# A change to a kernel

A Trainium2 kernel in raw Bass. Each change is traced through the code before it is run; then its result is given, and at the end why.

## The inputs

From the reference program:

~~~python
D_MODEL = 2048
BATCH = 1
SEQ = 2048
DEPTH = 1
CHUNK = 64
MEM_TOKENS = 256
MIX_WIDTH = D_MODEL
A_HEAD_DIM = 64
A_WIDTH = MIX_WIDTH // 2
A_HEADS = A_WIDTH // A_HEAD_DIM
A_KV_HEADS = max(1, A_HEADS // 8)
A_GROUP = A_HEADS // A_KV_HEADS
A_KV_WIDTH = A_KV_HEADS * A_HEAD_DIM
WINDOW = 128
WINDOW_CHUNKS = WINDOW // CHUNK
A_KEYS = WINDOW_CHUNKS * CHUNK
CONV_WIDTH = MIX_WIDTH // 4
CONV_TAPS = 3
MEM_HEADS = 4
MEM_WIDTH = MIX_WIDTH - A_WIDTH - CONV_WIDTH
MEM_HEAD_DIM = MEM_WIDTH // MEM_HEADS
N_BUCKETS = 32
MAX_DISTANCE = WINDOW
EPS = 1e-6
SPLIT_SIZES = (A_WIDTH, A_KV_WIDTH, A_KV_WIDTH, A_WIDTH,
               CONV_WIDTH, CONV_WIDTH, CONV_WIDTH, CONV_WIDTH,
               MEM_WIDTH, MEM_WIDTH)
IN_WIDTH = sum(SPLIT_SIZES)
kernel_name = "hymba_style_swa_sink_shortconv_memxattn_layer"
_drawn_inputs = setup_inputs
def setup_inputs(seed: int = 0) -> dict:
    key = jax.random.key(seed)
    ks = jax.random.split(key, 16)
    f32 = jnp.float32
    x = jax.random.normal(ks[0], (BATCH, SEQ, D_MODEL), f32)
    mem = jax.random.normal(ks[1], (BATCH, MEM_TOKENS, D_MODEL), f32)
    ln_gain = 1.0 + 0.02 * jax.random.normal(ks[2], (DEPTH, D_MODEL), f32)
    w_in = jax.random.normal(ks[3], (DEPTH, D_MODEL, IN_WIDTH), f32) * D_MODEL ** -0.5
    q_norm_a = 1.0 + 0.02 * jax.random.normal(ks[4], (DEPTH, A_HEAD_DIM), f32)
    k_norm_a = 1.0 + 0.02 * jax.random.normal(ks[5], (DEPTH, A_HEAD_DIM), f32)
    sinks = 0.5 * jax.random.normal(ks[6], (DEPTH, A_HEADS), f32)
    conv_w = jax.random.normal(ks[7], (DEPTH, CONV_TAPS, CONV_WIDTH), f32) * CONV_TAPS ** -0.5
    mem_ln_gain = 1.0 + 0.02 * jax.random.normal(ks[8], (DEPTH, D_MODEL), f32)
    w_mem_kv = jax.random.normal(ks[9], (DEPTH, D_MODEL, 2 * MEM_WIDTH), f32) * D_MODEL ** -0.5
    q_norm_m = 1.0 + 0.02 * jax.random.normal(ks[10], (DEPTH, MEM_HEAD_DIM), f32)
    k_norm_m = 1.0 + 0.02 * jax.random.normal(ks[11], (DEPTH, MEM_HEAD_DIM), f32)
    w_out = jax.random.normal(ks[12], (DEPTH, MIX_WIDTH, D_MODEL), f32) * MIX_WIDTH ** -0.5
    rel_bias = 0.5 * jax.random.normal(ks[13], (N_BUCKETS, A_HEADS), f32)
    return {"x": x, "mem": mem, "ln_gain": ln_gain, "w_in": w_in,
            "q_norm_a": q_norm_a, "k_norm_a": k_norm_a, "sinks": sinks, "conv_w": conv_w,
            "mem_ln_gain": mem_ln_gain, "w_mem_kv": w_mem_kv, "q_norm_m": q_norm_m,
            "k_norm_m": k_norm_m, "w_out": w_out, "rel_bias": rel_bias}
def setup_inputs(seed=0):
    import zlib
    import numpy as np
    out = dict(_drawn_inputs(seed))
    spreads = {}
    factors = {'ln_gain': 4.698,
     'q_norm_a': 57.51,
     'k_norm_a': 49.679,
     'sinks': 8.0,
     'mem_ln_gain': 41.3,
     'q_norm_m': 40.006,
     'k_norm_m': 40.375,
     'rel_bias': 8.0}
    for name, (base, spread) in spreads.items():
        noise = np.random.default_rng([zlib.crc32(name.encode()), seed]).standard_normal(out[name].shape)
        drawn = base * np.exp(spread * noise) if base else spread * noise
        out[name] = __import__('jax').numpy.asarray(drawn.astype(out[name].dtype))
    for name, factor in factors.items():
        out[name] = (out[name] * factor).astype(out[name].dtype)
    return out
~~~

## The kernel

This version passes the check below. Parts that the changes do not touch are left out, as marked.

~~~python
import itertools
import math
from contextlib import ExitStack
import numpy as np
import concourse.bass as bass
from concourse import mybir
F32 = mybir.dt.float32
F32R = mybir.dt.float32r
ALU = mybir.AluOpType
ACT = mybir.ActivationFunctionType
AX = mybir.AxisListType
P = 128
# ... lines 13 to 25 left out
TT = TOK // P
# ... lines 27 to 66 left out
CONV_FIRST_AT = 44
EDGES_AT = 8
CONV_UNIT = {45: 0, 47: 1}
CONV_AT = {49: (2, 3)}
LAST_SLOT = {}
_s = 0
for _j, _b in enumerate(BLOCKS):
    _s += KV_SLOTS if _b == "KV" else SB_SLOTS
    LAST_SLOT[_s - 1] = (_j, _b)
FIRST_TURNS = [[]] * 7 + [[0], [1, 2], [3, 4], [5, 6], [7, 8], [9], [10, 11], [12, 13], [14, 15]]
K_TURN_MEM = 12
FIRST_SQUARE_AT = (0, 2, 3, 4, 1, 5)
MEM_SQUARED = 5
FIRST_X_LOAD_AT = {0: 1, 1: 2, 2: 3}
BIAS_OUT_AT = 5
BIAS_IN_AT = 11
BIAS_LOADS = 8
VECS_AT = 1
MEM_PARTS = ((0, 4), (4, 8), (8, 16))
MEM_HIGH_AT = {1: (4, 5), 2: (6,), 3: (7,)}
FIRST_SCALE_AT = {3: (1,), 4: (2, 3)}
MEM_TURN_AT = {0: (2, 3), 1: (4, 5), 3: (6, 7)}
UNIT_TURNS = (3, 7)
ACT_QUADS = (0, 2, 3)
HIGH_QUADS = len(ACT_QUADS)
DVE_LOWS = (0, 3, 4, 5, 6, 7, 8)
LAST_RSQRT = 2 + TT
BIAS_AT = 3
MEM_GAIN, GAIN, TAPS, NORMS, VECS = 0, KT, 2 * KT, 2 * KT + 12, 2 * KT + 16
REL = KEYS + CHUNK - 1
ROW = REL + 1
PRODUCTS = (("A11", "B11"), ("S2", "T2"), ("A12", "B21"), ("S3", "T3"), ("S1", "T1"), ("A22", "T4"),
            ("S4", "B22"))
T_ROW = {"T1": 0, "T3": 1, "T4": 2, "T2": 3}
OPENS = (0, 1, 4)
HALF_K = KT // 2
PRODUCT_SLOTS = 4
PAIR_SLOTS = len(PRODUCTS) * PRODUCT_SLOTS
PAIRS = 8
GATE_COLUMNS = ((G_A, G_A + 512), (G_C, G_M))
OUT_SLOTS = PAIRS * PAIR_SLOTS
COMBINE_AT = {8: 1, 13: 2, 20: 4, 0: 6}
# ... lines 109 to 116 stand in the diff
X_LOAD_AT = {1: 0, 4: 1, 7: 2, 10: 3}
X_SQUARE_AT = {3: 0, 6: 1, 9: 2, 12: 3}
X_RSQRT_AT = {4: 0, 7: 1, 10: 2}
X_RSQRT_LATE_AT = {13: 3}
X_SCALE_AT = {5: 0, 8: 1, 10: 2, 14: 3}
X_FLIP_AT = {5: 0, 8: 1, 10: 2, 14: 3}
X_GAIN_AT = {6: 0, 9: 1, 13: 2, 15: 3}
H_STORE_AT = {7: 0, 10: 1, 15: 2, 16: 3}
H_LOAD_AT = {23: 1, 35: 0, 49: 3}
H_LOAD_POS = {1: 2}
H_SPLIT_AT = {47: (0, 1), 48: (2, 3, 4), 49: (5, 6, 7), 50: (8, 9), 51: (10, 11)}
H_SPLIT_NEXT = {0: (12, 13), 1: (14, 15)}
TOP_LOAD_AT = {35: 0}
TOP_LOAD_LATE = {2: 2, 3: 3}
LAST_LOAD_POS = {51: ("low", 0), 53: ("top", 1), 55: ("low", 2), 57: ("low", 1), 58: ("low", 3)}
HALF_LOAD_AT = {(0, 6): 0, (0, 12): 5, (0, 15): 4, (0, 18): 1, (0, 22): 2, (0, 26): 7, (1, 2): 6,
                (1, 6): 3}
X_HALF_LOAD_AT = {(2, 4): 0, (2, 6): 1, (2, 8): 2, (2, 23): 3, (3, 4): 4, (3, 6): 5, (3, 8): 6,
                  (3, 23): 7}
T_LOAD_AT = {7: 0, 11: 1, 18: 2, 24: 3, 29: 4, 33: 5, 38: 6, 43: 7}
T_SUM_AT = {8: (0, 0), 9: (0, 2), 15: (1, 0), 16: (1, 2), 19: (2, 0), 22: (2, 2), 25: (3, 0), 26: (3, 2),
            30: (4, 0), 31: (4, 2), 34: (5, 0), 35: (5, 2), 39: (6, 0), 40: (6, 2), 44: (7, 0),
            45: (7, 2)}
T_STORE_AT = {10: 0, 17: 1, 23: 2, 28: 3, 32: 4, 36: 5, 41: 6, 47: 7}
ROWS_STORE_AT = {36: 0}
ROWS_STORE_NEXT = {1: (1, 3, 2)}
ROWS_STORE_LATE = {4: 1, 5: 3, 6: 2}
def bucket_one_hot():
    rel = np.arange(REL) - (KEYS - 1)
    half, exact = BUCKETS // 2, BUCKETS // 4
    n = np.abs(rel)
    nf = np.maximum(n, 1).astype(np.float32)
    large = exact + (np.log(nf / np.float32(exact)) / np.float32(math.log(MAX_DISTANCE / exact))
                     * np.float32(half - exact)).astype(np.int32)
    bucket = np.where(rel > 0, half, 0) + np.where(n < exact, n, np.minimum(large, half - 1))
    return (np.arange(BUCKETS)[:, None] == bucket[None, :]).astype(np.float32)
def program(nc, x, mem, ln_gain, w_in, q_norm_a, k_norm_a, sinks, conv_w, mem_ln_gain, w_mem_kv,
            q_norm_m, k_norm_m, w_out, rel_bias, one_hot, gain_rows, bias_rows, q_rows,
            h_rows, half_rows, w_sums, out):
    x, mem, out = x[0], mem[0], out[0]
    w_in, w_mem_kv, w_out = w_in[0], w_mem_kv[0], w_out[0]
    ctx = ExitStack()
    with ctx:
# ... lines 160 to 163 left out
        def sem(name):
            return ctx.enter_context(nc.semaphore(name))
# ... lines 166 to 185 left out
        stage = sb("stage", [P, TT, 512])
# ... lines 187 to 195 left out
        p1 = xt[:, :].rearrange("p (t c) -> p t c", t=TT)
        u2 = nc.alloc_sbuf_tensor_at("u2", [P, TT, 512], F32, offset=vals_at)
        u3 = nc.alloc_sbuf_tensor_at("u3", [P, TT, 512], F32, offset=u3_at)
# ... lines 199 to 291 left out
        k_normed = sem("k_normed")
        k_turned = sem("k_turned")
        k_ready = sem("k_ready")
        mem_ready = sem("mem_ready")
        unmasked = sem("unmasked")
        q_squared = sem("q_squared")
        q_summed = sem("q_summed")
        q_meaned = sem("q_meaned")
        q_rstd = sem("q_rstd")
        scored = sem("scored")
        biased = sem("biased")
        masked = sem("masked")
        maxed = sem("maxed")
        shifted = sem("shifted")
        sink_ready = sem("sink_ready")
        exped = sem("exped")
        denom_ready = sem("denom_ready")
        inverted = sem("inverted")
        probs_ready = sem("probs_ready")
        turned = sem("turned")
        moved = [sem(f"moved{i}") for i in range(2)]
        probs_t_ready = sem("probs_t_ready")
        valued = sem("valued")
        o_ready = sem("o_ready")
        conv_first = sem("conv_first")
        conv_step = sem("conv_step")
        edge_step = sem("edge_step")
        silu_ready = sem("silu_ready")
        mixed = sem("mixed")
        rows_stored = sem("rows_stored")
        half_in = [sem(f"half_in{n}") for n in range(8)]
        x_gained = sem("x_gained")
        h_stored = sem("h_stored")
        h_in = [sem(f"h_in{n}") for n in range(4)]
        top_in = [sem(f"top_in{n}") for n in range(4)]
        low_in = [sem(f"low_in{n}") for n in range(4)]
        t_in = sem("t_in")
        t_step = sem("t_step")
        t_stored = sem("t_stored")
        s2_step = sem("s2_step")
        s_made = sem("s_made")
        a_hi_ready = sem("a_hi_ready")
        a_lo_ready = sem("a_lo_ready")
        p1_kept = sem("p1_kept")
        sums_read = sem("sums_read")
        stage_in = sem("stage_in")
        resid_added = sem("resid_added")
        stored = {c: sem(f"stored_{c}") for c in ("c11", "c12", "c21", "c22")}
        block = ctx.enter_context(nc.Block())
        OUT_DONE = GROUPS * 3 * USES + MEM_DONE
        def lows_of(count):
            return 2 * count - sum(1 for n in DVE_LOWS if n < count)
        def first_low_stands(eng, count):
            eng.wait_ge(lo_ready, lows_of(count) + 1)
        def second_low_stands(eng, count):
            if count in DVE_LOWS:
                eng.wait_ge(dve_low, DVE_LOWS.index(count) + 1)
            else:
                eng.wait_ge(lo_ready, lows_of(count) + 2)
        def product_stands(eng, r, i, t):
            n = r * len(PRODUCTS) + i
            if t < 3:
                eng.wait_ge(dense_done, OUT_DONE + 3 * n + t + 1)
            else:
                eng.wait_ge(half_used, 2 * (OUT_BASE + PRODUCT_SLOTS * (n + 1)))
        def product_banks(r, i):
            one, other = (ps_s, ps_t, ps_z, ps_o), acc
            first = (one, other) if r % 2 == 0 else (other, one)
            return first[i % 2]
        def gating(r):
            return r % 4 < 2
        def nth_pair(r):
            return 2 * (r // 4) + r % 2
        def x_row(rows, k):
            return rows.rearrange("p (x k a) -> p k x a", k=4, a=32)[:, k % 4]
        def tiles4(buf, kq):
            return buf[:, 4 * kq:4 * kq + 4, :].rearrange("p b t -> p (b t)")
        def a_tile(r, which, k):
            if gating(r):
                return x_row(tiles4(x_top if which == "top" else x_low, k // 4), k)
            return (half_top if which == "top" else half_low)[:, k, :].rearrange(
                "p (x a) -> p x a", a=32)
        def in_32s(tile):
            return tile.rearrange("p (x a) -> p x a", a=32)
        def a_source(j, h):
            r, i, s = j // PAIR_SLOTS, j % PAIR_SLOTS // PRODUCT_SLOTS, j % PRODUCT_SLOTS
            k, name = 2 * k_order(r, i)[s] + h, PRODUCTS[i][0]
            if name in ("S3", "S1", "S4"):
                return in_32s(s_sum[:, h, :])
            which, at = {"A11": ("top", k), "A12": ("top", HALF_K + k), "S2": ("low", k),
                         "A22": ("low", HALF_K + k)}[name]
            return a_tile(r, which, at)
# ... lines 384 to 390 left out
        def buffer_free(eng, r, block):
            if r == 0:
                return
            if gating(r - 1):
                eng.wait_ge(mixed, 16 * nth_pair(r - 1) + MIXED_COUNT[block] + 4)
            else:
                eng.wait_ge(stored[block], 16 * nth_pair(r - 1) + 16)
        def reads_of(r):
            return sum(READS_A_PAIR - 4 * gating(n) for n in range(r))
        def reads_in(r, i):
            return 4 * (i - (gating(r) and i > 2))
        def gated_rows(r, block):
            top = block[1] == "1"
            quarter = 2 * (r % 2) + (block[2] == "2")
# ... lines 405 to 410 left out
        def out_block(r, token_half, column_half):
            row, col = (r // 4) * 1024 + 512 * token_half, (r % 2) * 1024 + 512 * column_half
            return slice(row, row + 512), slice(col, col + 512)
# ... lines 414 to 422 left out
        def q_blocks(kind):
            return slice(12, 16) if kind == 2 else slice(4 * kind, 4 * kind + 4)
# ... lines 425 to 428 left out
        def a_query(a, c, p):
            rows = slice(64 * (p // 2), 64 * (p // 2) + 64)
# ... lines 431 to 434 left out
        def h_fetch(eng, group, kq, to, landed):
            eng.dma_start(to.rearrange("p (x y) -> p x y", y=4 * 32),
                          h_rows[group, :, :, P * kq:P * kq + P].rearrange("x p y -> p x y")
                          ).then_inc(landed, 16)
        def regions_scored(eng, g, kq):
            if kq == 0:
                eng.wait_ge(scored, g * UNITS + 8)
            elif kq == 1:
                eng.wait_ge(scored, g * UNITS + LAST_LOCAL + 1)
            elif kq == 2:
# ... lines 445 to 471 left out
        def first_rows(tile):
            if tile < 2:
                return (xt if tile == 0 else stage[:, :, :].rearrange("p a b -> p (a b)"))[:, :] \
# ... lines 475 to 477 left out
        def mem_load(eng, part, tile):
            first, end = MEM_PARTS[part]
            eng.dma_start(first_rows(tile)[:, first:end, :], rows_in(mem, tile)[:, first:end, :]
                          ).then_inc(mem_in[2 * part + tile], 16)
        @block.sync
        def _(sp):
            def weights(slot_mod, count, first, src):
                if not first:
# ... lines 486 to 597 left out
        @block.gpsimd
        def _(pool):
# ... lines 600 to 617 left out
            def query_root(g, kind, part):
                cols = slice(16 * part, 16 * part + 16)
# ... lines 620 to 625 left out
            def t_sum(g, n, first):
                done = 4 * (SB_SLOTS * g + n)
                b11, b12, b21, b22 = (stage[:, c, :] for c in range(4))
                if first == 0:
                    pool.wait_ge(t_in, 32 * (SB_SLOTS * g + n + 1))
                    nc.gpsimd.tensor_tensor(b11, b12, b11, ALU.subtract).then_inc(t_step, 1)
                    nc.gpsimd.tensor_tensor(b12, b22, b12, ALU.subtract).then_inc(t_step, 1)
                else:
                    pool.wait_ge(t_step, done + 2)
                    nc.gpsimd.tensor_tensor(b22, b22, b11, ALU.subtract).then_inc(t_step, 1)
                    pool.wait_ge(t_step, done + 3)
                    nc.gpsimd.tensor_tensor(b21, b21, b22, ALU.subtract).then_inc(t_step, 1)
            def first_root(at):
                tile = FIRST_SQUARE_AT[at]
                rsqrt((mem_scale if tile < 2 else x_scale)[:, tile:tile + 1], x_mean[:, tile:tile + 1], 1,
                      x_meaned, at + 1, x_rstd)
            def x_item(tile):
                rsqrt(x_scale[:, 0:1], x_mean[:, 0:1], 1, x_meaned, tile + 1, x_rstd)
            low(0, 0)
            low(1, 1)
            for s in range(MEM_SLOTS):
                if s == LAST_RSQRT:
                    first_root(s - 1)
                low((s + 2) % 4, s + 2)
                if 0 < s < LAST_RSQRT:
                    first_root(s - 1)
                if s == SB_SLOTS:
                    rsqrt(k_scale[:, :], k_mean[:, :], 8, k_meaned, 1, k_rstd)
            for g in range(GROUPS):
                base = g * GROUP_SLOTS + MEM_SLOTS
                for s in range(GROUP_SLOTS):
                    if s in X_RSQRT_AT:
                        x_item(2 + TT + g * TT + X_RSQRT_AT[s])
                    low((s + 2) % 4, base + s + 2)
                    if g:
                        for k in H_SPLIT_NEXT.get(s, ()):
                            h_low(g - 1, k)
                    if s in X_RSQRT_LATE_AT:
                        x_item(2 + TT + g * TT + X_RSQRT_LATE_AT[s])
                    if g < GROUPS - 1:
                        for k in H_SPLIT_AT.get(s, ()):
                            h_low(g, k)
                    if s == KV_SLOTS:
                        rsqrt(k_scale[:, :], k_mean[:, :], 8, k_meaned, g + 2, k_rstd)
                    for kind, part in RSQRT_AT.get(s, ()):
# ... lines 671 to 681 stand in the diff
                if first == 0:
                    pool.wait_ge(half_in[quarter + 4 * (block[1] == "2")], 16 * (r // 4) + 16)
                for t in range(first, end):
                    pool.wait_ge(silu_ready, 16 * nth_pair(r) + MIXED_COUNT[block] + t + 1)
                    to = rows[:, 4 * quarter + t, :]
                    nc.gpsimd.tensor_tensor(to, gates[:, t, :], to, ALU.mult).then_inc(mixed, 1)
            for j in range(OUT_SLOTS):
                if j + 2 < OUT_SLOTS:
                    low((j + 2) % 4, OUT_BASE + j + 2)
                r, at = j // PAIR_SLOTS, j % PAIR_SLOTS
                if gating(r):
# ... lines 693 to 707 stand in the diff
                mem_load(act, 0, tile)
            for s in (exped, probs_t_ready, o_ready):
                act.sem_inc(s, 1)
            for b in (2, 3):
                act.sem_inc(bank_free[b], MEM_USES)
            def high(slot_mod, count, early_slot=False):
                act.wait_ge(raw_in[slot_mod], (count - slot_mod) * 4 + 16)
                for half in range(2):
                    if not early_slot:
                        act.wait_ge(half_used, 2 * (count - 2) + half + 1)
                    nc.scalar.activation(w_hi[:, 2 * (slot_mod % 2) + half, :],
                                         raw[:, slot_mod, HALF * half:HALF * half + HALF],
                                         ACT.Copy).then_inc(hi_ready, 1)
            def x_load(g, n):
                act.wait_ge(x_flipped, g * TT + max(n - 1, 0) + 1)
                if g == n == 0:
                    act.wait_ge(k_meaned, 1)
                if g and n == 0:
                    act.wait_ge(x_free, 8 + g * KT + 8)
                if n == 1:
                    act.wait_ge(rows_stored, 64 * g)
                row = (g + 1) % GROUPS * TOK + n * P
                act.dma_start(x_bufs[n % 2], x[row:row + P, :]).then_inc(x_in, 16)
            def first_x_load(tile):
                act.dma_start(first_rows(2 + tile), rows_in(x, tile)).then_inc(first_in[tile], 16)
            def first_square(at):
                tile = FIRST_SQUARE_AT[at]
                if tile < 2:
                    for part in range(len(MEM_PARTS)):
                        act.wait_ge(mem_in[2 * part + tile], 16)
                else:
                    act.wait_ge(first_in[tile - 2], 16)
                act.wait_ge(x_squares, at)
                nc.scalar.activation(squares[:, :].rearrange("p (k c) -> p k c", c=P),
                                     first_rows(tile), ACT.Square,
                                     accum_out=x_sq[:, tile:tile + 1]).then_inc(x_squares, 1)
            def x_square(g, n):
                act.wait_ge(x_in, 16 * (TT * g + n) + 16)
                act.wait_ge(x_meaned, 2 + TT + g * TT + n)
                if g:
                    act.wait_ge(x_free, 8 + g * KT + 12)
                nc.scalar.activation(x_scratch, x_bufs[n % 2], ACT.Square,
# ... lines 750 to 803 left out
            def t_load(g, n):
                act.wait_ge(k_turned, g + 3)
                act.wait_ge(t_stored, 16 * (SB_SLOTS * g + n))
                for half in range(2):
# ... lines 808 to 811 left out
                    act.dma_start(stage[:, :, :].rearrange("p (h n) c -> p h n c", h=2)[:, :, half, :],
                                  src[:, col:col + 512].rearrange(
                                      "(h k p) c -> k p h c", h=2, p=P)[n]).then_inc(t_in, 16)
            def t_store(g, n):
                act.wait_ge(t_step, 4 * (SB_SLOTS * g + n + 1))
                act.dma_start(w_sums[g, :, P * n:P * n + P, :].rearrange("s p c -> p s c"),
                              stage[:, :, :]).then_inc(t_stored, 16)
            def values_kv(g, slots):
# ... lines 820 to 824 left out
                for t in range(TT):
                    sums_stand(act, g * DONE + MEM_DONE, t, slots)
                    nc.scalar.activation(stage[:, 2:4, t * P:t * P + P],
# ... lines 828 to 831 left out
                nc.scalar.activation(
                    vals[:, :, :, :, :].rearrange("p (t w) a b c -> p w t a b c", w=2)[:, 1, :, :, 0, :],
                    stage[:, 3, :].rearrange("p (t a c) -> p t a c", t=TT, a=A_KV),
                    ACT.Copy).then_inc(v_hi, 1)
            def evacuate(j, name, g, slots):
# ... lines 837 to 839 left out
                elif name in TOKEN_BLOCKS:
# ... lines 841 to 847 left out
                elif name == "C":
# ... lines 849 to 892 left out
            def attention_out(g, u):
# ... lines 894 to 896 left out
                if kind == "M":
                    to = ungated[:, 12 + 2 * c:14 + 2 * c, :].rearrange(
                        "p b (t i q) -> p b t i q", t=TT, i=4)[:, :, :, a, :]
                    nc.scalar.activation(to, ps_o[:, 0:256].rearrange("p (h t q) -> p h t q", h=2, t=TT),
# ... lines 901 to 918 left out
            for s in range(MEM_SLOTS):
                if s == SB_SLOTS - 1:
                    act.wait_ge(x_rstd, MEM_SQUARED)
                    for m in range(2):
                        act.wait_ge(half_used, 2 * SB_SLOTS) if m else act.wait_ge(dense_done, 1)
                        nc.scalar.activation(stage[:, 2 + m, :], acc[m][:, :], ACT.Copy,
# ... lines 925 to 947 left out
            def a_high(j, h):
# ... lines 949 to 953 left out
                elif name == "S2":
                    act.wait_ge(s2_step, 16 * (r // 2) + 4 * s + h + 3)
                elif gating(r):
# ... lines 957 to 960 left out
                elif name == "A11":
                    act.wait_ge(mixed, 32 * (r // 4) + 16)
                elif name == "A12" and kq == 0:
# ... lines 964 to 1021 left out
            def gate_silu(r, block):
                gp = nth_pair(r)
                if block == "c11":
                    if r == 0:
                        act.wait_ge(half_used, 2 * (OUT_BASE + 2))
                    else:
                        act.wait_ge(mixed, 16 * (gp - 1) + 4)
                        act.wait_ge(resid_added, 12 * 2 * (r // 4))
                for t in range(TT):
                    if block == "c11":
                        product_stands(act, r, 2, t)
                        nc.scalar.activation(stage[:, t, :], product_banks(r, 2)[t][:, :],
                                             ACT.Silu).then_inc(silu_ready, 1)
                    else:
                        i = {"c22": 4, "c21": 5, "c12": 6}[block]
                        act.wait_ge(sums_read, reads_of(r) + reads_in(r, i) - 4 + t + 1)
                        to = {"c22": u3, "c21": p1, "c12": u2}[block][:, t, :]
                        nc.scalar.activation(to, to, ACT.Silu).then_inc(silu_ready, 1)
            def rows_of(dram, r, token_half, column_half):
                rows, cols = out_block(r, token_half, column_half)
                return dram[rows, cols].rearrange("(t p) c -> p t c", p=P)
            for j in range(OUT_SLOTS):
                r, at = j // PAIR_SLOTS, j % PAIR_SLOTS
                n = nth_pair(r)
                if at == 1 and r and not gating(r - 1):
                    act.wait_ge(sums_read, reads_of(r))
                    act.dma_start(rows_of(out, r - 1, 0, 1), u2[:, :, :]).then_inc(stored["c12"], 16)
                if at == LAST_SILU_AT and r and gating(r - 1):
                    gate_silu(r - 1, "c12")
                if at == PRODUCT_SLOTS:
                    buffer_free(act, r, "c21")
                    for t in range(TT):
                        product_stands(act, r, 0, t)
                        nc.scalar.activation(p1[:, t, :], product_banks(r, 0)[t][:, :],
                                             ACT.Copy).then_inc(p1_kept, 1)
                if gating(r) and at in SILU_AT:
                    gate_silu(r, SILU_AT[at])
                if j + 2 < OUT_SLOTS:
                    high((j + 2) % 4, OUT_BASE + j + 2)
                    for h in range(2):
                        a_high(j + 2, h)
                if r == 0:
                    if at in ROWS_STORE_LATE:
                        rows_store(GROUPS - 1, ROWS_STORE_LATE[at])
                    if at in TOP_LOAD_LATE:
                        top_load(act, TOP_LOAD_LATE[at])
                if (r % 4, at) in HALF_LOAD_AT:
                    half_load(r, HALF_LOAD_AT[r % 4, at])
                if (r, at) in X_HALF_LOAD_AT:
                    x_half_load(X_HALF_LOAD_AT[r, at])
                if gating(r):
                    continue
# ... lines 1074 to 1082 stand in the diff
                    act.dma_start(rows_of(out, r, 0, 0), stage[:, :, :]).then_inc(stored["c11"], 16)
# ... lines 1084 to 1092 stand in the diff
                if at == 27:
                    act.wait_ge(sums_read, reads_of(r) + 20)
                    act.dma_start(rows_of(out, r, 1, 0), p1[:, :, :]).then_inc(stored["c21"], 16)
            for t in range(TT):
                act.wait_ge(sums_read, reads_of(PAIRS) - TT + t + 1)
                rows, cols = out_block(PAIRS - 1, 0, 1)
                act.dma_start(out[rows, cols].rearrange("(t p) c -> t p c", p=P)[t], u2[:, t, :]
                              ).then_inc(stored["c12"], 16)
            for c in ("c11", "c21", "c22"):
                act.wait_ge(stored[c], 16 * PAIRS // 2)
            act.wait_ge(stored["c12"], 16 * (PAIRS // 2 - 1 + TT))
        @block.vector
        def _(dve):
            dve.sem_inc(x_flipped, 1)
            nc.vector.memset(keys[:, :, :], 0.0).then_inc(c_dve, 1)
            nc.vector.memset(v_carry[:, :], 0.0).then_inc(c_dve, 1)
            nc.vector.memset(carry[:, :, :], 0.0).then_inc(c_dve, 1)
            nc.vector.memset(prev_mask[:, :], MASKED).then_inc(unmasked, 1)
            dve.wait_ge(c_dve, 3)
            def first_mean(at):
                tile = FIRST_SQUARE_AT[at]
                dve.wait_ge(x_squares, at + 1)
                nc.vector.tensor_scalar(x_mean[:, tile:tile + 1], x_sq[:, tile:tile + 1], 1.0 / D, EPS,
                                        ALU.mult, ALU.add).then_inc(x_meaned, 1)
            def first_scale(at):
                tile = FIRST_SQUARE_AT[at]
                dve.wait_ge(x_rstd, at + 1)
                rows = first_rows(tile)
                nc.vector.tensor_scalar(rows, rows, x_scale[:, tile:tile + 1], None,
                                        ALU.mult).then_inc(x_scaled, 1)
            def first_low(k):
                dve.wait_ge(x_hi, HIGH_QUADS + k + 1)
                nc.vector.scalar_tensor_tensor(
                    out=h_lo[:, k, :], in0=turn_banks[k % 2][:, :], scalar=gain[:, k:k + 1],
                    in1=h_hi[:, k, :].bitcast(F32), op0=ALU.mult,
                    op1=ALU.subtract).then_inc(x_free, 1)
            def mem_low(quad):
                tile, q = quad % 2, quad // 2
                if quad in ACT_QUADS:
                    dve.wait_ge(x_hi, ACT_QUADS.index(quad) + 1)
                else:
                    dve.wait_ge(mem_hi, sum(1 for n in range(quad + 1) if n not in ACT_QUADS))
                for j in range(4):
# ... lines 1136 to 1155 left out
            def x_mean_of(g, n):
                dve.wait_ge(x_squares, 2 + TT + g * TT + n + 1)
                nc.vector.tensor_scalar(x_mean[:, 0:1], x_sq[:, 0:1], 1.0 / D, EPS,
                                        ALU.mult, ALU.add).then_inc(x_meaned, 1)
# ... lines 1160 to 1177 left out
            def key_means(rows, sq, width, count, raw_wait, low_between=()):
# ... lines 1179 to 1183 left out
                nc.vector.tensor_reduce(k_sq[:, :], sq.rearrange("p (h d) -> p h d", d=width), AX.X,
                                        ALU.add).then_inc(k_summed, 1)
                dve.wait_ge(k_summed, count)
                nc.vector.tensor_scalar(k_mean[:, :], k_sq[:, :], 1.0 / width, EPS,
                                        ALU.mult, ALU.add).then_inc(k_meaned, 1)
# ... lines 1189 to 1205 left out
            def values_low(g, slots):
                v = vals[:, :, :, :, :].rearrange("p w a b c -> p w (a b c)").bitcast(F32)
                w = vals[:, :, :, :, :].rearrange("p w a b c -> p w (a b c)")
                for t in range(TT):
                    dve.wait_ge(kv_copied, TT * g + t + 1)
                    to = stage[:, 2:4, t * P:t * P + P]
                    nc.vector.tensor_tensor(to, acc[t][:, 0:256].rearrange("p (a c) -> p a c", a=2), to,
                                            ALU.add).then_inc(bank_free[t], 1)
                dve.wait_ge(v_hi, g + 1)
                odd = vals[:, :, :, :, :].rearrange("p (t w) a b c -> p w t a b c", w=2)[:, 1]
                nc.vector.tensor_tensor(odd[:, :, :, 1, :],
                                        stage[:, 3, :].rearrange("p (t a c) -> p t a c", t=TT, a=A_KV),
# ... lines 1218 to 1226 left out
            def query_means(g, kind):
                n = QCOLS[kind]
                dve.wait_ge(q_squared, g * 3 + kind + 1)
                nc.vector.tensor_reduce(
                    q_sq[:, 0:n], ungated[:, q_blocks(kind), :].rearrange(
                        "p t (h d) -> p (t h) d", h=n // 4), AX.X, ALU.add).then_inc(q_summed, 1)
                dve.wait_ge(q_summed, g * 3 + kind + 1)
                nc.vector.tensor_scalar(q_mean[:, 0:n], q_sq[:, 0:n], n / 4 / 512, EPS,
                                        ALU.mult, ALU.add).then_inc(q_meaned, 1)
            def scale_queries(g, kind, part):
                n = QCOLS[kind]
                dve.wait_ge(q_rstd, g * 5 + Q_PARTS_DONE[kind] - Q_PARTS[kind] + part + 1)
                t = slice(TT // Q_PARTS[kind] * part, TT // Q_PARTS[kind] * (part + 1))
# ... lines 1240 to 1243 left out
            def turn_queries(g, kind, first, end):
                parts = Q_PARTS_DONE[kind] - Q_PARTS[kind] + (end - 1) // (TT // Q_PARTS[kind]) + 1
                dve.wait_ge(q_normed, g * 5 + parts)
                for t in range(first, end):
                    rows = early[:, q_blocks(kind), :][:, t, :].rearrange("p (h c j) -> p j h c", h=4, j=4)
                    if kind == 2:
                        to = flat(ungated, kind).rearrange("p (j h t a) -> p j h t a", j=4, h=4, t=TT)[
                            :, :, :, t, :]
                    else:
                        to = flat(ungated, kind).rearrange("p (j t h a) -> p j t h a", j=4, h=4, t=TT)[
                            :, :, t, :, :]
                    last = nc.vector.transpose(to, rows)
# ... lines 1256 to 1262 left out
            def attention_sum(g, u):
# ... lines 1264 to 1266 left out
                for h in range(2):
                    o = ungated[64 * h:64 * h + 64, 4 * a:4 * a + 4, CHUNK * c:CHUNK * c + CHUNK
                                ].rearrange("p b (e q) -> p b e q", e=2)
                    last = nc.vector.tensor_tensor(o, hi[:, h], o, ALU.add)
# ... lines 1271 to 1278 left out
            def softmax(g, u):
# ... lines 1280 to 1291 left out
                else:
# ... lines 1293 to 1297 left out
                    for half in range(2):
                        last = nc.vector.tensor_tensor(
                            pb[:, 256 * half:256 * half + 256], pair_bank(2 * half)[:, 0:256],
                            bias[:, 4 * a + 2 * half:4 * a + 2 * half + 2, :].rearrange(
                                "p b k -> p (b k)"), ALU.add)
                    last.then_inc(biased, 1)
                    dve.wait_ge(biased, A + 1)
                    if c == 0:
                        dve.wait_ge(unmasked, min(g, 1) + 1)
                        prev = pb.rearrange("p (b k) -> p b k", b=4)[:, :, 0:CHUNK]
                        nc.vector.tensor_scalar(prev, prev, prev_mask[:, 0:1], None,
                                                ALU.add).then_inc(masked, 1)
# ... lines 1310 to 1316 left out
                    nc.vector.tensor_tensor(sink_in[:, :], sink_p[:, 4 * a:4 * a + 4], shift[:, :],
                                            ALU.add).then_inc(sink_ready, 1)
                    beside_exp(g, UNIT_SLOTS[u])
                    dve.wait_ge(exped, U + 2)
                    nc.vector.tensor_tensor(denom[:, :], total[:, :], sink_exp,
                                            ALU.add).then_inc(denom_ready, 1)
# ... lines 1323 to 1336 left out
            def conv_block(g, b):
# ... lines 1338 to 1343 left out
                link(nc.vector.scalar_tensor_tensor(
                    out=y[:, 1:], in0=u[:, 0:TOK - 1], scalar=taps[:, 1, b:b + 1], in1=y[:, 1:],
                    op0=ALU.mult, op1=ALU.add), 1)
                link(nc.vector.scalar_tensor_tensor(
                    out=y[:, 2:], in0=u[:, 0:TOK - 2], scalar=taps[:, 0, b:b + 1], in1=y[:, 2:],
                    op0=ALU.mult, op1=ALU.add), 2)
            def edge_products(g):
# ... lines 1351 to 1358 left out
                nc.vector.tensor_tensor(edge[:, :, 0], edge[:, :, 0], edge_of[:, :],
                                        ALU.add).then_inc(edge_step, 1)
            def conv_edges(g):
# ... lines 1362 to 1364 left out
                nc.vector.tensor_tensor(y, y, edge[:, :, :], ALU.add).then_inc(conv_step, 1)
                nc.vector.tensor_copy(carry[:, :, :], early[:, 8:12, TOK - 2:TOK]).then_inc(conv_step, 1)
                dve.wait_ge(conv_step, g * CONV_STEPS + 2)
            def evacuate(j, name, g, slots):
# ... lines 1369 to 1371 left out
                elif name == "X":
# ... lines 1373 to 1379 left out
                elif name == "B":
# ... lines 1381 to 1415 left out
            mem_keys = stage[:, 2:4, :].rearrange("p m c -> p (m c)")
# ... lines 1417 to 1436 left out
            def a_sum(j, h):
# ... lines 1438 to 1442 left out
                elif name == "S1":
                    ins = (a_tile(r, "top", k), s2, ALU.add)
                elif name == "S4":
# ... lines 1446 to 1454 left out
                nc.vector.tensor_tensor(in_32s(s_sum[:, h, :]), *ins).then_inc(s_made, 1)
            def a_low(j, h):
                dve.wait_ge(a_hi_ready, 2 * j + h + 1)
                hi, lo = a_parts(j, h)
                nc.vector.tensor_tensor(in_32s(lo), a_source(j, h), in_32s(hi.bitcast(F32)),
                                        ALU.subtract).then_inc(a_lo_ready, 1)
            def s2_tiles(r, n):
                k0 = 2 * k_order(r, 1)[n]
                if gating(r):
                    for kq in (k0 // 4, 2 + k0 // 4):
                        dve.wait_ge(low_in[kq], 16 * (r // 4) + 16)
                    dve.wait_ge(top_in[k0 // 4], 16 * (r // 4) + 16)
                else:
                    dve.wait_ge(mixed, 32 * (r // 4) + (24 if k0 >= 4 else 28))
                for k in (k0, k0 + 1):
                    low = a_tile(r, "low", k)
                    nc.vector.tensor_tensor(low, low, a_tile(r, "top", k),
                                            ALU.subtract).then_inc(s2_step, 1)
                for k in (k0, k0 + 1):
                    low = a_tile(r, "low", k)
                    dve.wait_ge(s2_step, 16 * (r // 2) + 4 * n + (k - k0) + 1)
                    nc.vector.tensor_tensor(low, low, a_tile(r, "low", HALF_K + k),
                                            ALU.add).then_inc(s2_step, 1)
            def last_mix(r, block, first, end):
                quarter, rows = gated_rows(r, block)
                gates = {"c21": p1, "c12": u2}[block]
                if first == 0:
                    dve.wait_ge(half_in[quarter + 4 * (block[1] == "2")], 16 * (r // 4) + 16)
                dve.wait_ge(mixed, 16 * nth_pair(r) + MIXED_COUNT[block] + first)
                for t in range(first, end):
                    dve.wait_ge(silu_ready, 16 * nth_pair(r) + MIXED_COUNT[block] + t + 1)
                    to = rows[:, 4 * quarter + t, :]
                    nc.vector.tensor_tensor(to, gates[:, t, :], to, ALU.mult).then_inc(mixed, 1)
            def combine(r, i):
                out_to, addend = {1: (u2, p1), 2: (stage, stage), 3: (u3, p1), 4: (u3, u3), 5: (p1, p1),
                                  6: (u2, u2)}[i]
                if i == 1:
                    dve.wait_ge(p1_kept, 4 * r + 4)
                    buffer_free(dve, r, "c12")
                elif i == 3:
                    buffer_free(dve, r, "c22")
                elif i == 4 and gating(r):
# ... lines 1497 to 1506 stand in the diff
                    nc.vector.tensor_tensor(out_to[:, t, :], product_banks(r, i)[t][:, :],
                                            addend[:, t, :], ALU.add).then_inc(sums_read, 1)
            for g in range(GROUPS):
                base = g * GROUP_SLOTS + MEM_SLOTS
                last = g == GROUPS - 1
                for s in range(GROUP_SLOTS):
                    if last and s >= GROUP_SLOTS - 2:
                        for h in range(2):
                            a_low(s - GROUP_SLOTS + 2, h)
                    if s in LAST_SLOT:
                        evacuate(*LAST_SLOT[s], g, base + s + 1)
                    if s == KV_SLOTS:
                        def kv_raw():
                            for t in range(TT):
                                dve.wait_ge(bank_free[t], g * USES + MEM_USES + 1)
                        key_means(stage[:, 2, :], stage[:, 1, :], A_HEAD, g + 2, kv_raw)
                        key_scale(stage[:, 2, :], 8, A_HEAD, g + 2)
                    if s == K_TURN_SLOT:
                        keys_in(g)
                    if s == EDGES_AT:
                        edge_products(g)
                    if s in VALUES_AT and UNIT[VALUES_AT[s]][0] == "A":
                        attention_sum(g, VALUES_AT[s])
                    if s in SPLIT_AT and s not in SCORES_AT:
                        probs_low(g, SPLIT_AT[s])
                    if s in SCORES_AT:
                        softmax(g, SCORES_AT[s])
                        turn_probs(g, SCORES_AT[s])
                    if s in MEAN_AT:
                        query_means(g, MEAN_AT[s])
                    for kind, part in SCALE_AT.get(s, ()):
                        scale_queries(g, kind, part)
                    if s in Q_TURN_AT:
                        turn_queries(g, *Q_TURN_AT[s])
                    if s in X_FLIP_AT:
                        x_flip(g, X_FLIP_AT[s])
                    if s in X_GAIN_AT:
                        x_gain(g, X_GAIN_AT[s])
                    if s == CONV_FIRST_AT:
                        conv_edges(g)
                    for b in CONV_AT.get(s, ()):
                        conv_block(g, b)
# ... lines 1549 to 1570 left out
        @block.tensor
        def _(pe):
# ... lines 1573 to 1578 left out
            def split_product(dst, st, mv, first, last):
                nc.tensor.matmul(dst, st[0], mv[0], start=first, stop=False)
# ... lines 1581 to 1604 left out
            def token_slot(s, slots, par, count, uses, hi, lo, tiles, tiles_low=None):
# ... lines 1606 to 1612 left out
                for h, kk, t in in_order(inner, tiles, edge_slot):
# ... lines 1614 to 1624 left out
                    if s == slots - 1 and h == 1 and kk == inner - 1 and t < tiles - 1:
                        last.then_inc(dense_done, 1)
                    if t == tiles - 1 and kk == inner - 1:
                        last.then_inc(half_used, 1)
            def key_value_slot(s, par, count, uses):
# ... lines 1630 to 1634 left out
                for h, kk, t in in_order(2, TT, edge_slot):
# ... lines 1636 to 1639 left out
                    k, cols = 4 * s + 2 * h + kk, slice(width * kk, width * kk + width)
                    tokens = slice(P * t, P * t + P)
# ... lines 1642 to 1651 left out
            def product_slot(j):
# ... lines 1653 to 1656 left out
                for h in range(2):
# ... lines 1658 to 1660 left out
                    for t in range(TT):
                        if s == h == 0:
                            before_product(r, i, t)
                        cols = slice(P * t, P * t + P)
                        at = 2 * par + h
                        first = s == h == 0 and i in OPENS
# ... lines 1667 to 1671 left out
                        nc.tensor.matmul(banks[t][:, :], st[0], mv[0],
                                         start=first, stop=False, skip_group_check=True)
# ... lines 1674 to 1682 left out
            def before_product(r, i, t):
                if i == 2:
                    pe.wait_ge(p1_kept, 4 * r + t + 1)
                elif i > 2:
                    if i == 4 and gating(r):
                        pe.wait_ge(silu_ready, 16 * nth_pair(r) + t + 1)
                    else:
                        pe.wait_ge(sums_read, reads_of(r) + (reads_in(r, i - 2) - 4) + t + 1)
                elif r:
                    pe.wait_ge(sums_read, reads_of(r - 1) + reads_in(r - 1, 5 + i) - 4 + t + 1)
                elif i == 0:
# ... lines 1694 to 1715 left out
            def scores(g, u):
# ... lines 1717 to 1725 left out
                if kind == "M":
# ... lines 1727 to 1729 left out
                    elif g:
# ... lines 1731 to 1735 left out
                else:
                    if LOCAL[u]:
                        pe.wait_ge(probs_ready, g * UNITS + LOCAL.index(LOCAL[u] - 1) + 1)
                    elif g:
                        pe.wait_ge(probs_ready, (g - 1) * UNITS + LAST_LOCAL + 1)
                    for p in PAIR_ORDER:
                        rows = slice(64 * (p // 2), 64 * (p // 2) + 64)
# ... lines 1743 to 1771 left out
            def turn_keys(g):
# ... lines 1773 to 1776 left out
                for t in range(TT):
                    last = nc.tensor.transpose(ps_t[:, P * t:P * t + P],
                                               stage[:, 2, P * t:P * t + P], ident[:, :])
# ... lines 1780 to 1787 left out
            for s in range(MEM_SLOTS):
# ... lines 1789 to 1806 left out
                if s == K_TURN_MEM:
                    pe.wait_ge(k_normed, 1)
                    pe.wait_ge(bias_sb, 1)
                    for half in range(2):
                        for h in range(M_HEADS):
                            last = nc.tensor.transpose(
                                (ps_o if half == 0 else ps_z)[:, P * h:P * h + P],
                                stage[:, 2 + half, P * h:P * h + P], ident[:, :])
                        last.then_inc(k_turned, 1)
            for g in range(GROUPS):
                base = g * GROUP_SLOTS + MEM_SLOTS
                at = 0
                for j, name in enumerate(BLOCKS):
                    uses = g * USES + MEM_USES + j
                    for s in range(KV_SLOTS if name == "KV" else SB_SLOTS):
# ... lines 1822 to 1825 left out
                        elif name in TOKEN_BLOCKS:
# ... lines 1827 to 1870 left out
~~~

## The check

Each version is built for the chip and then run in the instruction-level simulator with its race detector on. The run must end, and the outputs must be finite and agree with the reference within bounds. A version can fail by a data race, a semaphore race, a deadlock, NaN or inf, wrong values, a read of memory that it has not written, or a refusal by the build. The simulator fills memory that was never written with NaN and refuses most reads of bytes that still belong to an earlier tile. The race detector takes semaphore waits and drains, with what follows from them, as order. Queue order serves between TensorE's matmuls and transposes, except in the row-tile case below; on another engine it does not order a compute instruction's write after an earlier compute instruction's read, whatever the distance. It also counts as data races, when nothing orders them, two engines on one PSUM bank and 32-partition quadrant, reads included; two matmuls from different row tiles of one tiling mode into one bank and quadrant; and two Pool instructions in which different Q7 cores both read or both write the same 16 partitions, the cores being counted from each operand's start partition. A wait on an engine's compute instruction covers its earlier compute instructions. Most reads of SBUF or PSUM bytes last written under another tensor's name are refused, padding included.

## Change 1, to the kernel above

~~~diff
--- before.py
+++ after.py
@@ -109,8 +109,11 @@
 COMBINE_LATE_AT = {17: 3, 25: 5}
 READS_A_PAIR = 4 * (len(PRODUCTS) - 1)
 SILU_AT = {12: "c11", 21: "c22", 26: "c21"}
-MIX_AT = {13: ("c11", 0, 2), 14: ("c11", 2, 4), 21: ("c22", 0, 3), 22: ("c22", 3, 4),
+MIX_AT = {18: ("c11", 0, 2), 19: ("c11", 2, 4), 21: ("c22", 0, 2), 26: ("c22", 2, 4),
           27: ("c21", 0, 2)}
+RESID_AT = {18: ("c22", 0, 8, 2), 19: ("c22", 2, 8, 2), 20: ("c21", 0, 12, 3), 21: ("c21", 2, 12, 4),
+            26: ("c12", 0, 4, 5), 27: ("c12", 2, 4, 5)}
+RESID_LOADS = 5
 LAST_SILU_AT = 1
 LAST_MIX_AT = {0: ("c21", 2, 4), 6: ("c12", 0, 2), 7: ("c12", 2, 4)}
 MIXED_COUNT = {"c11": 0, "c22": 4, "c21": 8, "c12": 12}
@@ -671,11 +674,13 @@
                         query_root(g, kind, part)
                     if s in T_SUM_AT:
                         t_sum(g, *T_SUM_AT[s])
-            def add_resid(r, to, t, made, loaded):
-                pool.wait_ge(sums_read, reads_of(r) + made)
-                pool.wait_ge(stage_in, 64 * nth_pair(r) + loaded)
-                nc.gpsimd.tensor_tensor(to[:, t, :], to[:, t, :], stage[:, t, :],
-                                        ALU.add).then_inc(resid_added, 1)
+            def add_resid(r, block, first, made, loads):
+                to = {"c22": u3, "c21": p1, "c12": u2}[block]
+                pool.wait_ge(stage_in, 16 * (RESID_LOADS * nth_pair(r) + loads))
+                for t in (first, first + 1):
+                    pool.wait_ge(sums_read, reads_of(r) + made + (t + 1 if block == "c22" else 0))
+                    nc.gpsimd.tensor_tensor(to[:, t, :], to[:, t, :], stage[:, t, :],
+                                            ALU.add).then_inc(resid_added, 1)
             def mix(r, block, first, end):
                 quarter, rows = gated_rows(r, block)
                 gates = {"c11": stage, "c22": u3, "c21": p1, "c12": u2}[block]
@@ -693,15 +698,8 @@
                     if at in MIX_AT:
                         mix(r, *MIX_AT[at])
                     continue
-                if at in (9, 10):
-                    for t in (2 * (at - 9), 2 * (at - 9) + 1):
-                        add_resid(r, u2, t, t + 1, 16)
-                if at in (18, 19):
-                    for t in (2 * (at - 18), 2 * (at - 18) + 1):
-                        add_resid(r, u3, t, 8 + t + 1, 48)
-                if at in (21, 22):
-                    for t in (2 * (at - 21), 2 * (at - 21) + 1):
-                        add_resid(r, p1, t, 12, 64)
+                if at in RESID_AT:
+                    add_resid(r, *RESID_AT[at])
         @block.scalar
         def _(act):
             for tile in range(2):
@@ -1074,9 +1072,6 @@
                 if at == 2:
                     act.wait_ge(mixed, 32 * (r // 4) + 20)
                     act.wait_ge(resid_added, 12 * n)
-                    act.dma_start(stage[:, :, :], rows_of(x, r, 0, 1)).then_inc(stage_in, 16)
-                if at == 11:
-                    act.wait_ge(resid_added, 12 * n + 4)
                     act.dma_start(stage[:, :, :], rows_of(x, r, 0, 0)).then_inc(stage_in, 16)
                 if at == 14:
                     act.wait_ge(sums_read, reads_of(r) + 8)
@@ -1084,9 +1079,14 @@
                 if at == 16:
                     act.wait_ge(stored["c11"], 16 * n + 16)
                     act.dma_start(stage[:, :, :], rows_of(x, r, 1, 1)).then_inc(stage_in, 16)
-                if at == 20:
+                if at in (19, 20):
+                    tiles = slice(2 * (at - 19), 2 * (at - 19) + 2)
+                    act.wait_ge(resid_added, 12 * n + 2 * (at - 19) + 2)
+                    act.dma_start(stage[:, tiles, :], rows_of(x, r, 1, 0)[:, tiles, :]
+                                  ).then_inc(stage_in, 16)
+                if at == 23:
                     act.wait_ge(resid_added, 12 * n + 8)
-                    act.dma_start(stage[:, :, :], rows_of(x, r, 1, 0)).then_inc(stage_in, 16)
+                    act.dma_start(stage[:, :, :], rows_of(x, r, 0, 1)).then_inc(stage_in, 16)
                 if at == 21:
                     act.wait_ge(sums_read, reads_of(r) + 16)
                     act.dma_start(rows_of(out, r, 1, 1), u3[:, :, :]).then_inc(stored["c22"], 16)
@@ -1497,10 +1497,12 @@
                     dve.wait_ge(sums_read, reads_of(r) + reads_in(r, 3))
                 elif not gating(r):
                     if i == 2:
-                        dve.wait_ge(stage_in, 64 * nth_pair(r) + 32)
+                        dve.wait_ge(stage_in, 16 * (RESID_LOADS * nth_pair(r) + 1))
                     elif i == 4:
+                        dve.wait_ge(resid_added, 12 * nth_pair(r) + 4)
+                    elif i == 5:
                         dve.wait_ge(resid_added, 12 * nth_pair(r) + 8)
-                    elif i == 5:
+                    elif i == 6:
                         dve.wait_ge(resid_added, 12 * nth_pair(r) + 12)
                 for t in range(TT):
                     product_stands(dve, r, i, t)
~~~

### Trace

1. Hunks in order.
 - Constants: `MIX_AT` moves the gated pairs' c11 mixes to slots 18 and 19, and splits c22 over 21 and 26. `RESID_AT` and `RESID_LOADS = 5` are new.
 - Pool `add_resid`: takes a block, a first tile, `made` and `loads`; touches u2, u3, p1, `stage`, `sums_read`, `stage_in`, `resid_added`.
 - Pool slot loop: three hard-coded resid places become one `RESID_AT` lookup.
 - Scalar, at 2 and 11: the c12 x rows are no longer loaded first; the c11 rows load at 2.
 - Scalar, at 19, 20 and 23: c21 rows load in two halves, and c12 rows last.
 - Vector `combine`: new thresholds for i = 2, 4, 5 and 6.

2. Gated mixes. The order of `mixed` stays c11 (4), c22 (8), c21 (first two by Pool, last two by Vector), c12 (16), as `MIXED_COUNT` expects. Slots 18, 19, 21, 26, 27 keep that order. For r=0, c11 needs `half_in[0]` (loaded at (0,6)) and c22 needs `half_in[5]` (loaded at (0,12)). For r=1 these are `half_in[2]` (0,22) and `half_in[7]` (0,26). Silu for c11 is at 12 and for c22 at 21, both ahead of the mixes. At r=1, `gate_silu` waits `mixed >= 4`, produced in r=0 slots 18 and 19. Vector's `last_mix` for c21 waits `mixed` 10, reached at Pool slot 27. No cycle appears in the printed lines; the bodies of the half-loads are left out.

3. Counts of `stage_in`. A plain pair now issues five DMAs: at 2, 16, 19, 20, 23. With n=0 the totals are 16, 32, 48, 64, 80; with n=1 they run from 96 to 160; the last plain pair, r=7, has n=3 and ends at 320. `combine` i=2 waits 16*(5n+1), and Pool waits 5n+2, +3, +4, +5. The totals agree with the loads.

4. Counts of `resid_added`. Pool order is c22 (slots 18, 19), c21 (20, 21), c12 (26, 27), hence 4, 8, 12. Combine 4 writes u3 and waits 12n+4, combine 5 writes p1 and waits +8, combine 6 writes u2 and waits +12. The next pair's load waits 12n, and the c11 silu at r=4 waits 24, which is two pairs of 12. Consistent.

5. Does each resid add follow its data? `sums_read` is 4 after combine 1, 8 after 2, 12 after 3. The c22 add waits 8+t+1, so u3 tile t from combine 3 stands. The c21 add waits 12, by which time combines 1 and 3 have finished reading p1. The c12 add waits 4, when u2 is complete; combine 6 is the next writer of u2 and waits 12n+12. All operands are SBUF tiles and the op is unchanged, so Pool may run it.

6. Reuse of `stage`. The load at 2 keeps `mixed` 32*(r//4)+20 and `resid_added` 12n. Combine 2 adds in place, and the c11 store waits `sums_read` 8. The load at 16 waits `stored["c11"]`. The load at 19 writes tiles 0 and 1 after `resid_added` 12n+2, so after Pool read them. The load at 20 writes tiles 2 and 3 after 12n+4. The load at 23 writes everything after 12n+8. Every write after a read is covered.

7. Deadlock? Scalar at 19 waits for Pool's slot 18, which needs combine 3 at Vector 17 and `low` for j+2 = 20; Scalar's `high` for that was issued at its slot 18. Scalar at 20 waits for Pool's slot 19, which needs slot 21's high, issued in Scalar 19 ahead of the load. Pool 20 waits for the load issued at Scalar 19. Vector's combine 4 at 20 waits for Pool 19. Scalar at 23 waits for Pool 21, fed by Scalar 20. Pool 26 and 27 use the load from 23, ahead of Vector's combine 6 at the next slot 0. The chain runs forward.

8. Can two loads on `stage_in` be in flight at once? The removed code kept one at a time: each load waited for adds that had themselves waited for the preceding load. Pairwise for the new loads, n=0:
 - Load 2 after load 1: through `stored["c11"]`, `sums_read` 8 and combine 2's wait 16. Ordered.
 - Load 3 after load 2: `resid_added` 2 comes from an add that waited `stage_in` 32. Ordered.
 - Load 5 after loads 3 and 4: `resid_added` 8 comes from an add that waited 64, and 64 requires both. Ordered.
 - Load 4 after load 3: the wait is `12 * n + 2 * (at - 19) + 2`, that is 4. Those four are all c22 adds, whose `stage_in` wait was 32 (load 2). Nothing here mentions load 3.

9. Does another wait between Scalar 19 and 20 close the gap between loads 3 and 4? The first consumer of load 3 is Pool's `RESID_AT[20]`, whose add raises `resid_added` to 5. Load 4 asks only for 4. Combine 4 at Vector 20 also asks for 4. Scalar's `high(22)` waits on `half_used` from the matmuls; product 5's `before_product` waits on `sums_read` of combine 3. Combine 5, which asks for 8, sits at Vector 25. So loads 3 and 4 may be outstanding together.

10. What does that do to Pool's wait of 48? Pool slot 20 waits `16 * (RESID_LOADS * nth_pair(r) + loads)` = 48 with the base at 32. Load 3 and load 4 each contribute up to 16. The Trainium skill's DMA page says a DMA's engines finish independently, completion is not FIFO per issuing engine, and two in-flight DMAs sharing one semaphore can let such a wait pass before the earlier one has landed. Both come from the Scalar queue, which gives no completion order. The value 48 can thus be met by load 4's increments, and Pool would then read `stage` tiles 0 and 1 while load 3 still writes them.

11. Is it only a matter of timing? Load 3 may well finish before load 4 is issued, since a slot passes between them. But no wait says so, and a detector that accepts only semaphore waits and what follows from them as order has no edge. The rest of the kernel fits that reading: `half_in`, `top_in`, `low_in` and `mem_in` are separate semaphores for loads that may overlap, and the paired `t_in` loads are waited for only at their total of 32.

12. Weighing: counts, reuse and progress all close. The one open place is the intermediate wait of 16*(5n+3) with loads 3 and 4 both able to raise `stage_in`, first met at r=2, slot 20. The ambiguous wait is the primary fault, and an unordered read of `stage` follows from it. The forecast is a semaphore race, with some chance that the checker lets it through.

Verdict before the run: it fails with a semaphore race (chance of passing: 17 in 100).

### Result

The version failed with a semaphore race.

~~~text
SemaphoreRace: Pool (I-3760) waits for semaphore $225 stage_in >= 48, which can be met by Activation (I-8567) (incremented it to 48) and also by Activation (I-8580) (incremented it to 64): on hardware the wait may pass after either.
~~~

## Trying a fix

Steps 8 to 10 found this: `stage_in >= 48` is Pool's wait at r=2, slot 20, and I-8567 and I-8580 are Scalar's loads at slots 19 and 20. The second must follow the first's completion; a wait before it keeps both half loads and their semaphore.

~~~diff
--- before.py
+++ after.py
@@ -1082,4 +1082,6 @@
                 if at in (19, 20):
                     tiles = slice(2 * (at - 19), 2 * (at - 19) + 2)
+                    if at == 20:
+                        act.wait_ge(stage_in, 16 * (RESID_LOADS * n + 3))
                     act.wait_ge(resid_added, 12 * n + 2 * (at - 19) + 2)
                     act.dma_start(stage[:, tiles, :], rows_of(x, r, 1, 0)[:, tiles, :]
~~~

Scalar now waits for 80n+48 before the load that raises `stage_in` to 80n+64, so that increment follows those Pool counts, whichever wait passes first. The new wait needs only a DMA issued one slot earlier, so it adds no cycle. The other loads already follow adds or combines that waited for their predecessors. The remaining risk is a second fault hidden behind this one, in the moved mixes, whose half loads are partly left out. Chance of passing: 88 in 100.

The patched version passed the check.

The pass confirms that `stage_in >= 48` can no longer be met by the second half load, and that the added wait brings no deadlock; the patched version was not run on a chip. The patch cures the fault. It gives up the overlap of the two half loads and holds Scalar's later instructions until the first has landed. No other printed place needs mending, and the moved mixes were not tested alone.

## Why change 1 failed

The rule, from the message and the Trainium skill's DMA page: where a wait asks for less than the total of the DMAs raising its semaphore, a DMA that it does not count has to be issued after the wait, or after the counted ones have landed.

Before the change, the c21 rows came in one load behind `resid_added` 12n+8, after adds that had waited for the preceding load.

On a chip the add could read `stage` tiles 0 and 1 early (not run): the page reports stale partitions from a semaphore shared in this way.

The trace in hindsight. Steps 8 to 10 decided it and hold. The result settles step 11's doubt: the checker does not accept the slot between the loads as order. The unordered read of `stage` in step 12 has the same cause, and the patched version closes both with one wait. Step 2 rested partly on left-out half-load bodies, as it said. Steps 3 to 7 found nothing else, and the patched version keeps the slots, counts and `resid_added` thresholds that they checked.

To carry over. When one DMA load is split into parts that share a semaphore, check whether the second part's issue waits for the first, directly or through something that itself waited for it; if not, an intermediate wait value can be met by either part.
